# A change to a kernel

A Trainium2 kernel in raw Bass. Each change is traced through the code before it is run; then its result is given, and at the end why.

## The inputs

From the reference program:

~~~python
D_MODEL = 2048
BATCH = 1
SEQ = 256
DEPTH = 1
CHUNK = 64
QBLOCK = 128
EPS = 1e-6
MLA_HEADS = 8
MLA_NOPE = 128
MLA_ROPE = 64
MLA_V = 128
MLA_QK = MLA_NOPE + MLA_ROPE
Q_LORA = 512
KV_LORA = 256
ROPE_THETA = 10000.0
DSA_HEADS = 8
DSA_HD = 128
IDX_HEADS = 16
IDX_HD = 64
DSA_TOPK = 256
REL_BUCKETS = 32
REL_MAX_DIST = 128
PEER_HEADS = 8
PEER_NKEYS = 128
PEER_EXPERTS = PEER_NKEYS * PEER_NKEYS
PEER_DKEY = 256
PEER_TOPK = 16
MIX_WIDTH = MLA_HEADS * MLA_V + DSA_HEADS * DSA_HD
IN_SPLITS = (Q_LORA, KV_LORA, MLA_ROPE,
             DSA_HEADS * DSA_HD, DSA_HEADS * DSA_HD, DSA_HEADS * DSA_HD,
             IDX_HEADS * IDX_HD, IDX_HD, IDX_HEADS)
IN_WIDTH = sum(IN_SPLITS)
IN_OFFSETS = tuple(int(o) for o in np.cumsum(IN_SPLITS)[:-1])
kernel_name = "hybrid_mla_dsa_peer_block"
_drawn_inputs = setup_inputs
def setup_inputs(seed: int = 0) -> dict:
    key = jax.random.key(seed)
    ks = jax.random.split(key, 20)
    f32 = jnp.float32
    def nrm(k, shape, scale):
        return jax.random.normal(k, shape, f32) * scale
    def gain(k, shape):
        return 1.0 + 0.01 * jax.random.normal(k, shape, f32)
    return {
        "x": nrm(ks[0], (BATCH, SEQ, D_MODEL), 1.0),
        "g_attn": gain(ks[1], (DEPTH, D_MODEL)),
        "w_in": nrm(ks[2], (DEPTH, D_MODEL, IN_WIDTH), D_MODEL ** -0.5),
        "g_cq": gain(ks[3], (DEPTH, Q_LORA)),
        "g_ckv": gain(ks[4], (DEPTH, KV_LORA)),
        "w_uq": nrm(ks[5], (DEPTH, Q_LORA, MLA_HEADS * MLA_QK), Q_LORA ** -0.5),
        "w_ukv": nrm(ks[6], (DEPTH, KV_LORA, MLA_HEADS * (MLA_NOPE + MLA_V)), KV_LORA ** -0.5),
        "g_mla_q": gain(ks[7], (DEPTH, MLA_QK)),
        "g_mla_k": gain(ks[8], (DEPTH, MLA_QK)),
        "g_dsa_q": gain(ks[9], (DEPTH, DSA_HD)),
        "g_dsa_k": gain(ks[10], (DEPTH, DSA_HD)),
        "rel_bias": nrm(ks[11], (REL_BUCKETS, DSA_HEADS), 0.5),
        "w_o": nrm(ks[12], (DEPTH, MIX_WIDTH, D_MODEL), MIX_WIDTH ** -0.5),
        "g_ffn": gain(ks[13], (DEPTH, D_MODEL)),
        "w_pq": nrm(ks[14], (DEPTH, D_MODEL, PEER_HEADS * PEER_DKEY), D_MODEL ** -0.5),
        "sub_keys": nrm(ks[15], (DEPTH, PEER_HEADS, 2, PEER_NKEYS, PEER_DKEY // 2), (PEER_DKEY // 2) ** -0.5),
        "u_tab": nrm(ks[16], (DEPTH, PEER_EXPERTS, D_MODEL), D_MODEL ** -0.5),
        "v_tab": nrm(ks[17], (DEPTH, PEER_EXPERTS, D_MODEL), PEER_HEADS ** -0.5),
    }
def setup_inputs(seed=0):
    import zlib
    import numpy as np
    out = dict(_drawn_inputs(seed))
    spreads = {}
    factors = {'g_cq': 8.0,
     'g_ckv': 7.848,
     'g_mla_q': 8.0,
     'g_mla_k': 8.0,
     'g_dsa_q': 41.918,
     'g_dsa_k': 42.111,
     'g_ffn': 24.16,
     'rel_bias': 6.302}
    for name, (base, spread) in spreads.items():
        noise = np.random.default_rng([zlib.crc32(name.encode()), seed]).standard_normal(out[name].shape)
        drawn = base * np.exp(spread * noise) if base else spread * noise
        out[name] = __import__('jax').numpy.asarray(drawn.astype(out[name].dtype))
    for name, factor in factors.items():
        out[name] = (out[name] * factor).astype(out[name].dtype)
    return out
~~~

## The kernel

This version passes the check below. Parts that the changes do not touch are left out, as marked.

~~~python
import math
from contextlib import ExitStack
import concourse.bass as bass
import numpy as np
from concourse import mybir
def build_block(nc, io):
    F32 = mybir.dt.float32
    F32R = mybir.dt.float32r
    U32 = mybir.dt.uint32
    BF16 = mybir.dt.bfloat16
    ALU = mybir.AluOpType
    ACT = mybir.ActivationFunctionType
    AX = mybir.AxisListType.X
    ds = bass.ds
    P = 128
    SEQ, D = io["x"].shape
    TT = SEQ // P
    KD = D // P
    IN_W = io["w_in"].shape[1]
    QL, CKV, ROPE = 512, 256, 64
    NH, NOPE, HD = 8, 128, 128
# ... lines 22 to 24 left out
    TOPK, NKEY = 16, 128
# ... lines 26 to 35 left out
    UNIT = 1024
# ... lines 37 to 44 left out
    XW = D // NX
# ... lines 46 to 49 left out
    N_DN = SEQ - P
    NRING, NROW = 4, 6
    N_PICK = NH * TOPK
# ... lines 53 to 57 left out
    with ExitStack() as ctx:
        def sb(name, shape, dt=F32):
            return ctx.enter_context(nc.sbuf_tensor(name, shape, dt))
        def sem(name):
            return ctx.enter_context(nc.semaphore(name))
# ... lines 63 to 73 left out
        acts = sb("acts", [P, NKEY * SEQ])
# ... lines 75 to 79 left out
        ident = sb("ident", [P, P])
# ... lines 81 to 87 left out
        ps = ctx.enter_context(nc.psum_tensor("ps", [P, 8, 512], F32))
# ... lines 89 to 130 left out
        A_HF = NKEY * N_DN
        A_HS = A_HF + KD * N_DN
        A_ACC = A_HS + D
        A_ROW = A_ACC + D
        A_SCORE = A_ROW + 2 * D
        A_LIST = A_SCORE + TT * D
        A_TK = NKEY * SEQ - HOT
        assert A_LIST + 4 * NKEY <= A_TK
        hF = region(A_HF, KD * N_DN).rearrange("p (k t) -> p k t", k=KD)
        hs = region(A_HS, D)
        acc = region(A_ACC, D)
        row = [region(A_ROW + D * i, D) for i in range(2)] + [late[:, (2 + i) * D:(3 + i) * D] for i in range(4)]
        x2 = [acc, region(A_WU, D)]
# ... lines 144 to 147 left out
        subk = region(A_SUBK, 16 * NKEY).rearrange("p (c n) -> p c n", c=16)
        expert_no, used_sum = region(A_LIST, NKEY), region(A_LIST + NKEY, NKEY)
        unit_rows, value_rows = region(A_LIST + 2 * NKEY, NKEY).bitcast(U32), region(A_LIST + 3 * NKEY, N_PICK).bitcast(U32)
        ring = [raw_all[:, 2 * UNIT * i:2 * UNIT * i + 2 * UNIT] for i in range(2)] + [late[:, 2 * UNIT * i:2 * UNIT * i + 2 * UNIT] for i in range(2)]
        first_units = [region(2 * UNIT * i, 2 * UNIT) for i in range(2)]
        idx = sel[:, 0:N_PICK].bitcast(U32)
        w_sp = sel[:, N_PICK:2 * N_PICK]
        a_sel = sel[:, 2 * N_PICK:3 * N_PICK]
        assert A_TK + 1504 <= NKEY * SEQ
        A_ONES = FIRST_G * N_DN
# ... lines 158 to 163 left out
        pair16 = lambda at: region(A_TK + 1280 + at, 32).rearrange("p (f j) -> p f j", f=2)
# ... lines 165 to 167 left out
        hot0 = [at[:, 0:8 * P].rearrange("p (t f n) -> p t f n", t=4, f=2) for at in (hot_a, hot_b)]
        hot1 = [at[:, 8 * P:HOT].rearrange("p (t n) -> p t n", t=4) for at in (hot_a, hot_b)]
        gate_part = [gate_hi[:, :].bitcast(F32), slotT[:, 2, :]]
        assert A_TK <= NKEY * SEQ - HOT
        def gate_sums(par):
            return ps[:, 4 + 2 * par:6 + 2 * par, :].rearrange("p b (t f e) -> p (b t) f e", t=2, f=2)
        acts_c = [region(N_DN * c, N_DN) for c in range(NKEY)]
        acts_e = region(0, NKEY * N_DN).rearrange("p (e t) -> p e t", t=N_DN)
        x_rest, o_rest = region(0, D), region(D, D)
        outT = region(2 * D, KD * N_DN).rearrange("p (k t) -> p k t", k=KD)
# ... lines 178 to 187 left out
        raw_ready = [sem(f"raw_ready{i}") for i in range(NRAW)]
        hi_done, lo_done, piece_used = sem("hi_done"), sem("lo_done"), sem("piece_used")
        xT_in = [sem(f"xT_in{i}") for i in range(KD // 2)]
        x_in = [sem(f"x_in{i}") for i in range(NX)]
        const_in, gain_in, mask_in, wu_in = sem("const_in"), sem("gain_in"), sem("mask_in"), sem("wu_in")
        hot_in, vec_mm, vec_ready, vec_out, bias_in = sem("hot_in"), sem("vec_mm"), sem("vec_ready"), sem("vec_out"), sem("bias_in")
        x_back, subk_in, x2_done, x2_stored, x2_back = sem("x_back"), sem("subk_in"), sem("x2_done"), sem("x2_stored"), sem("x2_back")
        x_sq, x_sum, x_root, rs_ready, diag_done = sem("x_sq"), sem("x_sum"), sem("x_root"), sem("rs_ready"), sem("diag_done")
        xT_mm, hThi_done, hTlo_done = sem("xT_mm"), sem("hThi_done"), sem("hTlo_done")
        proj_done, c_root, cn_done = sem("proj_done"), sem("c_root"), sem("cn_done")
        side_mm, side_done = sem("side_mm"), sem("side_done")
        sq_done, ss_done, h_root, tok_ready, acc_done = sem("sq_done"), sem("ss_done"), sem("h_root"), sem("tok_ready"), sem("acc_done")
        first_hi, first_lo = sem("first_hi"), sem("first_lo")
        logit_mm, logit_done, exp_done, prob_done = sem("logit_mm"), sem("logit_done"), sem("exp_done"), sem("prob_done")
        pT_mm, pT_done, y_mm, yhi_done, ylo_done = sem("pT_mm"), sem("pT_done"), sem("y_mm"), sem("yhi_done"), sem("ylo_done")
        qr_done, score_mm, score_done = sem("qr_done"), sem("score_mm"), sem("score_done")
        head_step, slot_ready, cexp_done, slot_done = sem("head_step"), sem("slot_ready"), sem("cexp_done"), sem("slot_done")
        slotT_mm, slotT_done, ones_set, applied = sem("slotT_mm"), sem("slotT_done"), sem("ones_set"), sem("applied")
        gelu_done, hot_eq, hot_done, gate_mm, low_out, gated = sem("gelu_done"), sem("hot_eq"), sem("hot_done"), sem("gate_mm"), sem("low_out"), sem("gated")
        unit_in = [sem(f"unit_in{i}") for i in range(NRING)]
        first_in = [sem(f"first_in{i}") for i in range(2)]
        value_in = [sem(f"value_in{i}") for i in range(NRING)]
# ... lines 210 to 215 stand in the diff
        out_ready, out_sent = sem("out_ready"), sem("out_sent")
        dve_chain, act_chain = sem("dve_chain"), sem("act_chain")
        JOBS = [(g, pr, b) for g in range(2) for pr in range(NH // 2) for b in range(TT)]
        kv_h = [kv[b].rearrange("p (h d) -> p h d", h=NH) for b in range(TT)]
        qm_h = [qm[b].rearrange("p (h d) -> p h d", h=NH) for b in range(TT)]
        def head_blocks(src, off, g):
            return [src[:, off + 128 * (4 * g + i):off + 128 * (4 * g + i) + 128] for i in range(4)]
        def nope_blocks(src, g):
            return [src[:, 4 * g + i, 0:NOPE] for i in range(4)]
        W_IN_ORDER = [0, 1, 7, 8, 9, 2, 3, 4, 5, 6]
        SLOTS = 8 * (N_IN - 2) + 16
        LATENT_T = {2: (0, 1, 2, 3), 3: (4, 5)}
# ... lines 228 to 235 left out
        for b, slots in ((0, (18, 19, 20)), (1, (21, 24, 22))):
            t = slice(b * P, b * P + P)
# ... lines 238 to 242 left out
        for b, slot_no in ((0, 26), (1, 28)):
            t = slice(b * P, b * P + P)
# ... lines 245 to 247 left out
        for b in range(TT):
            t = slice(b * P, b * P + P)
# ... lines 250 to 265 left out
        N_EARLY = sum(g[0] < DOTS_AT for g in groups)
        SIDE_DOT = SIDE_T + N_EARLY
        SIDE_T2 = SIDE_DOT + DOTS
        SIDE_END = SIDE_T2 + len(groups) - N_EARLY
        def side_bank(x):
            return 4 + x % 4
        NT = 4
        def norm_bank(k):
            return 4 + k % NT
# ... lines 275 to 287 stand in the diff
            if g < 2:
# ... lines 289 to 296 stand in the diff
        @block.sync
        def _(sp):
            def load(u, j, src):
                if not (isinstance(u, int) and u < NRAW):
                    sp.wait_ge(lo_done, u * 2 - 2 * (NRAW - 1))
                dst = raw[j % NRAW][:, 0:src.free_size()]
                if len(src.shape) == 3:
                    dst = dst.rearrange("p (k n) -> p k n", k=src.shape[1])
                sp.dma_start(dst, src).then_inc(raw_ready[j % NRAW], 16)
            win = io["w_in"].rearrange("(k p) n -> p k n", p=P)
            for n in range(8):
                k = slice(2 * n, 2 * n + 2)
                if n:
                    sp.dma_start(xT[:, k, :], io["xT"][:, k, :]).then_inc(xT_in[n], 16)
                load(n, n, win[:, k, 0:512])
            sp.dma_start(ident[:, :], io["ident"]).then_inc(const_in, 16)
            sp.dma_start(eps[:, :], io["eps"]).then_inc(const_in, 16)
            for j in range(8):
                load(8 + j, j, win[:, 2 * j:2 * j + 2, 512:1024])
            with sp.Fori(7, N_IN - 1) as n:
                for j in range(8):
                    load(n * 8 + (j - 40), j, win[:, 2 * j:2 * j + 2, ds(n * 512, 512)])
            for j in range(8):
                load(32 + j, j, win[:, 2 * j:2 * j + 2, 512 * (N_IN - 1):IN_W])
            with sp.Fori(2, 7) as n:
                for j in range(8):
                    load(n * 8 + (24 + j), j, win[:, 2 * j:2 * j + 2, ds(n * 512, 512)])
            wo = io["w_o"].rearrange("(k p) n -> p k n", p=P)
            for group in range(2):
                with sp.Fori(0, D // 512) as n:
                    for j in range(4):
                        k = 8 * group + 2 * j
                        load(n * 4 + (B_WO + 16 * group + j), j, wo[:, k:k + 2, ds(n * 512, 512)])
            def u_unit(v):
                return io["u_tab"][ds(v * P, P), :]
            with sp.Fori(0, U_PQ // 8) as i:
                for j in range(4):
                    load(i * 4 + (B_PQ + j), j, io["w_pq"][ds(i * (4 * P) + j * P, P), :])
            sp.wait_ge(piece_used, 2 * B_PQ + 2)
            for j in range(2):
                sp.dma_start(first_units[j], u_unit(j)).then_inc(first_in[j], 16)
            with sp.Fori(U_PQ // 8, U_PQ // 4) as i:
                for j in range(4):
                    load(i * 4 + (B_PQ + j), j, io["w_pq"][ds(i * (4 * P) + j * P, P), :])
            for j in range(2):
                sp.wait_ge(lo_done, 2 * (B_U + 2 * j + 1) - 2 * (NRAW - 1))
                sp.dma_start(ring[j], u_unit(NRING + j)).then_inc(unit_in[j], 16)
            sp.wait_ge(piece_used, 2 * B_U)
            for j in range(2, NRING):
                sp.dma_start(ring[j], u_unit(j)).then_inc(unit_in[j], 16)
            sp.wait_ge(unit_used, 3)
            sp.dma_start(ring[2], u_unit(NRING + 2)).then_inc(unit_in[2], 16)
            with sp.Fori(2, NKEY // NRING) as i:
                for j in range(0, NRING, 2):
                    sp.wait_ge(unit_used, i * NRING + (j + 1 - NRING))
                    sp.dma_start(ring[j], u_unit(i * NRING + j)).then_inc(unit_in[j], 16)
            def v_unit(u):
                sp.wait_ge(unit_used, NKEY + u + 1 - NRING)
                sp.dma_start(ring[u % NRING], io["v_tab"][u * P:u * P + P, :]).then_inc(unit_in[u % NRING], 16)
            for u in (0, 2, *range(NRING, V_FULL)):
                v_unit(u)
            sp.wait_ge(x2_stored, 16)
            for n in range(4):
                sp.wait_ge(unit_used, NKEY + 24 + 16 * n)
                cols = slice(512 * n, 512 * n + 512)
                sp.dma_start(x_rest[:, cols], io["x2_scratch"][:, cols]).then_inc(x2_back, 16)
            sp.wait_ge(row_used, 2 * N_PICK)
            sp.dma_start(io["out"][0:P, :], acc).then_inc(out_sent, 16)
            for n in range(4):
                sp.wait_ge(out_ready, 2 * n + 2)
                cols = slice(n * 512, n * 512 + 512)
                sp.dma_start(io["out"][P:SEQ, cols], o_rest[:, cols]).then_inc(out_sent, 16)
            sp.wait_ge(out_sent, 16 * 5)
            sp.wait_ge(x2_stored, 16)
            sp.wait_ge(vec_out, 16)
        @block.gpsimd
        def _(pool):
            pool.dma_start(acts[0:32, A_BIAS:A_BIAS + 512], io["bucket_hot"]).then_inc(hot_in, 16)
            pool.dma_start(acts[0:32, A_BIAS + 512:A_BIAS + 520], io["rel_bias"]).then_inc(hot_in, 16)
            pool.wait_ge(piece_used, 1)
            pool.dma_start(iota[:, :], io["iota"]).then_inc(mask_in, 16)
            pool.dma_start(early[:, 1280:1408], io["rope_tab"]).then_inc(mask_in, 16)
            pool.dma_start(early[:, 512:1024], io["chunk_mask"]).then_inc(mask_in, 16)
            pool.dma_start(early[:, 1408:1536], io["rope_gain"].to_broadcast([P, 128])).then_inc(mask_in, 16)
            x_cols, x_rows = acts[:, 0:TT * D].rearrange("p (b d) -> p b d", b=TT), io["x"].rearrange("(b p) d -> p b d", p=P)
            for n in range(NX):
                pool.wait_ge(piece_used, 2 * n + 2)
                cols = slice(n * XW, n * XW + XW)
                pool.dma_start(x_cols[:, :, cols], x_rows[:, :, cols]).then_inc(x_in[n], 16)
# ... lines 386 to 391 left out
            pool.dma_start(io["bias_scratch"], acts[0:8, A_VEC:A_VEC + 512].unsqueeze(1).to_broadcast([8, SKEW, 512])).then_inc(vec_out, 16)
            pool.wait_ge(vec_out, 16)
            for b in range(TT):
                for p in range(0, P, SKEW):
                    first = SEQ - 1 - b * P - p
                    src = bass.AP(io["bias_scratch"].tensor, first, [[511, SKEW], [512 * SKEW, NH], [1, SEQ]])
# ... lines 398 to 403 left out
            pool.dma_start(row[1], io["g_row"].to_broadcast([P, D])).then_inc(gain_row_in, 16)
# ... lines 405 to 407 left out
            def gather(r):
                kind, n = ROWS[r]
# ... lines 410 to 417 left out
                if r >= NROW:
                    pool.wait_ge(row_used, r + 1 - NROW)
                if kind == "u":
                    pool.indirect_dma_start(row[r % NROW], None, io["u_rows"], bass.IndirectOffsetOnAxis(ap=idx[:, n:n + 1], axis=0)).then_inc(row_in[r % NROW], 16)
                else:
                    pool.indirect_dma_start(row[r % NROW], None, io["v_tab"], bass.IndirectOffsetOnAxis(ap=value_rows[:, n:n + 1], axis=0),
                                            bounds_check=LAST_ROW, oob_is_err=False).then_inc(row_in[r % NROW], 16)
            def gathers(first, end):
                for r in range(first, end):
                    gather(r)
            gathers(0, NROW)
            pool.wait_ge(score_done, 2 * NH)
            pool.wait_ge(x2_stored, 16)
            pool.memset(region(A_ONES, NKEY * N_DN - A_ONES), 1.0).then_inc(ones_set, 1)
            gathers(NROW, ROWS_U)
            done = ROWS_U
            for u in range(V_FULL, NKEY):
                for k, (first, end) in enumerate(UNIT_GROUPS):
                    if u == first:
                        pool.wait_ge(unit_ready, k + 1)
                pool.wait_ge(unit_used, NKEY + u + 1 - NRING)
                pool.indirect_dma_start(ring[u % NRING], None, io["v_tab"], bass.IndirectOffsetOnAxis(ap=unit_rows[:, u:u + 1], axis=0),
                                        bounds_check=LAST_ROW, oob_is_err=False).then_inc(value_in[u % NRING], 16)
                end = ROWS_U + (len(ROWS) - ROWS_U) * (u + 1 - V_FULL) // (NKEY - V_FULL)
# ... lines 442 to 444 left out
        def _(act):
# ... lines 446 to 451 left out
            def split_hi(u, j, w=PIECE):
                act.wait_ge(raw_ready[j % NRAW], (u - j % NRAW) * (16 // NRAW) + 16)
                for half in range(2):
                    if not (isinstance(u, int) and 2 * u + half < NPART):
                        act.wait_ge(piece_used, u * 2 + (half + 1 - NPART))
                    nc.scalar.activation(whi[(2 * j + half) % NPART][:, 0:w], raw[j % NRAW][:, half * w:half * w + w], ACT.Copy).then_inc(hi_done, 1)
            def norm_square(nth, xs, junk_to, b, n):
# ... lines 459 to 462 left out
                cols = slice(n * XW, n * XW + XW)
                nc.scalar.activation(junk_to[b][:, cols], xs[b][:, cols], ACT.Square, accum_out=ss_part[:, b, n:n + 1]).then_inc(x_sq, 1)
# ... lines 465 to 491 left out
            def exps(j):
                S = P * (JOBS[j][2] + 1)
# ... lines 494 to 499 left out
            def probT_out(j):
                S = P * (JOBS[j][2] + 1)
# ... lines 502 to 504 left out
                nc.scalar.activation(probT[j % 2][:, 0:2 * S], ps[:, 6, 0:2 * S], ACT.Copy).then_inc(pT_done, 1)
            def y_out(j):
# ... lines 507 to 510 left out
                nc.scalar.activation(dst, ps[:, 7, 0:256].rearrange("p (h t) -> p h t", h=2), ACT.Copy).then_inc(yhi_done, 1)
# ... lines 512 to 530 left out
            for s in range(SLOTS):
                split_hi(16 + s, s, width(W_IN_ORDER[s // 8 + 2]) if s < 8 * (N_IN - 2) else PIECE)
                if s in FIRST_AT:
                    for k in range(2 * FIRST_AT.index(s), 2 * FIRST_AT.index(s) + 2):
                        act.wait_ge(piece_used, 16 * (N_IN - 1) + k + 1)
                        nc.scalar.activation(hT_hi[:, k, :], y_first[:, k, :], ACT.Copy).then_inc(first_hi, 1)
# ... lines 537 to 571 left out
                for c in range(2 * (s - 1 - DOTS_AT), 2 * (s - 1 - DOTS_AT) + 2):
                    if 0 <= c < DOTS:
                        S = P * (c // (IH // 2) + 1)
# ... lines 575 to 613 left out
            def queries_out(c):
                act.wait_ge(piece_used, 2 * (B_PQ + PQ_UNITS.index((c, 1))) + 2)
                nc.scalar.activation(qr[:, c, :], ps[:, c % 2, 0:SEQ], ACT.Copy).then_inc(qr_done, 1)
            def scores_out(hp):
                for b in range(TT):
                    g = TT * hp + b
                    act.wait_ge(score_mm, g + 1)
                    nc.scalar.activation(score[b][:, 2 * hp:2 * hp + 2, :], ps[:, 2 + g % 4, 0:2 * P].rearrange("p (c n) -> p c n", c=2),
                                         ACT.Copy, scale=rs_x[:, b:b + 1]).then_inc(score_done, 1)
# ... lines 623 to 632 left out
            scores_out(NH - 1)
            act.wait_ge(x2_stored, 16)
            def gelu(c):
# ... lines 636 to 641 left out
                nc.scalar.activation(dst, ps[:, c % 4, 0:N_DN], ACT.Gelu).then_inc(gelu_done, 1)
            def hot_scale(g):
                act.wait_ge(hot_eq, g + 1)
                hot = hot0[g % 2]
                for k in range(4):
                    t = 4 * g + k
                    nc.scalar.activation(hot[:, k, 0, :], hot[:, k, 1, :].bitcast(F32), ACT.Copy, scale=gate_part[0][:, t:t + 1]).then_inc(hot_done, 1)
                act.wait_ge(hot_done, 8 * g + 4)
                for k in range(4):
                    t = 4 * g + k
                    nc.scalar.activation(hot[:, k, 1, :], hot[:, k, 1, :].bitcast(F32), ACT.Copy, scale=gate_part[1][:, t:t + 1]).then_inc(hot_done, 1)
            def gate_low_out(g):
# ... lines 654 to 656 left out
                nc.scalar.activation(gate_low[:, :].rearrange("p (t e) -> p t e", t=4), gate_sums(g % 2)[:, :, 1, :], ACT.Copy).then_inc(low_out, 1)
            def row_gelu(h):
                act.wait_ge(row_used, U_LAST[h] + 1)
                cols = slice(TOPK * h, TOPK * h + TOPK)
                nc.scalar.activation(a_sel[:, cols], a_sel[:, cols], ACT.Gelu).then_inc(a_done, 1)
            scale_after = {group_chunk(g) - 1: g for g in range(N_GRP)}
            low_after = {group_chunk(g): g for g in range(N_GRP)}
            def odd_unit(c):
                act.wait_ge(unit_used, c + 1 - NRING)
                src = io["u_tab"] if c < NKEY else io["v_tab"]
                act.dma_start(ring[c % NRING], src[c % NKEY * P:c % NKEY * P + P, :]).then_inc(unit_in[c % NRING], 16)
            for c in range(NKEY):
# ... lines 669 to 671 left out
                if c == FIRST_G - 4:
                    act.wait_ge(slot_ready, TT * NH)
# ... lines 674 to 676 left out
                if c in scale_after:
                    hot_scale(scale_after[c])
                for h in range(NH):
                    if c == WEIGH_AT.get(h):
                        row_gelu(h)
            def units_used(first, end):
                for u in range(first, end):
                    if u >= V_FULL + 12:
# ... lines 685 to 690 stand in the diff
                units_used(first, end)
            for h in range(NH):
# ... lines 693 to 700 stand in the diff
            links = [0]
            V = nc.vector
            def link(*ins):
                for i in ins:
                    i.then_inc(dve_chain, 1)
                links[0] += len(ins)
                dve.wait_ge(dve_chain, links[0])
            def split_lo(u, j, w=PIECE):
                for half in range(2):
# ... lines 710 to 715 left out
            def norm_sum(nth):
                dve.wait_ge(x_sq, 2 * NX * (nth + 1))
                V.tensor_reduce(ss_x, ss_part, AX, ALU.add).then_inc(x_sum, 1)
# ... lines 719 to 721 left out
            def norm_lo(nth, gain, k):
                dve.wait_ge(hThi_done, nth * KD + k + 1)
                V.scalar_tensor_tensor(hT_lo[:, k, :], norm_chunk(nth, k), gains[:, gain + k:gain + k + 1],
                                       hT_hi[:, k, :].bitcast(F32), ALU.mult, ALU.subtract).then_inc(hTlo_done, 1)
# ... lines 726 to 729 left out
            for u in range(16):
                split_lo(u, u)
                for k in range(2 * u + 2, min(2 * u + 4, KD)):
                    norm_lo(0, G_ATTN, k)
                if u == 9:
                    dve.wait_ge(vec_mm, 1)
                    V.tensor_copy(acts[0:8, A_VEC:A_VEC + 512], ps[0:8, 7, :]).then_inc(vec_ready, 1)
# ... lines 737 to 740 left out
            def per_head(b, kind, n):
                return rs_h[:, b, kind, :].unsqueeze(2).to_broadcast([P, NH, n])
            tmp = [rope_tmp[i].rearrange("p (h c) -> p h c", h=NH) for i in range(4)]
            half = ROPE // 2
            TURNS = ((0, 0), (1, 1), (0, 1), (1, 0))
            def rope_products(b):
                q = qm_h[b][:, :, NOPE:QK]
                k = proj[b][:, O_KR:O_KR + ROPE]
                link(V.tensor_tensor(q, q, rope_gain[:, 0, :].unsqueeze(1).to_broadcast([P, NH, ROPE]), ALU.mult),
                     V.tensor_tensor(k, k, rope_gain[:, 1, :], ALU.mult))
                link(*[V.tensor_tensor(tmp[i], q[:, :, part * half:part * half + half],
                                       rope_tab[:, f, b, :].unsqueeze(1).to_broadcast([P, NH, half]), ALU.mult) for i, (part, f) in enumerate(TURNS)])
            def rotated_queries(b):
                qp = qpad.rearrange("p (a r d) -> p a r d", r=2, d=128)
                ops = []
                for r in range(2):
                    t4 = [t.rearrange("p (a r) c -> p a r c", r=2)[:, :, r, :] for t in tmp]
                    ops.append(V.tensor_tensor(qp[:, :, r, r * ROPE:r * ROPE + half], t4[0], t4[1], ALU.subtract))
                    ops.append(V.tensor_tensor(qp[:, :, r, r * ROPE + half:r * ROPE + ROPE], t4[2], t4[3], ALU.add))
                link(*ops)
            def rotated_keys(b):
                k, kt, rot = proj[b][:, O_KR:O_KR + ROPE], rope_tmp[0], rope_tmp[4]
                link(*[V.tensor_tensor(kt[:, i * half:i * half + half], k[:, part * half:part * half + half], rope_tab[:, f, b, :], ALU.mult)
                       for i, (part, f) in enumerate(TURNS)])
                link(V.tensor_tensor(rot[:, 0:half], kt[:, 0:half], kt[:, half:2 * half], ALU.subtract),
                     V.tensor_tensor(rot[:, half:ROPE], kt[:, 2 * half:3 * half], kt[:, 3 * half:4 * half], ALU.add))
                V.tensor_tensor(krot.rearrange("p (h d) -> p h d", h=NH), rot.unsqueeze(1).to_broadcast([P, NH, ROPE]), per_head(b, 1, ROPE), ALU.mult).then_inc(tok_ready, 1)
            def score_keys(c):
                b, pr = c // (IH // 2), c % (IH // 2)
                S = P * (b + 1)
                acc = work[b][:, 0:S]
                dve.wait_ge(side_done, SIDE_DOT + c + 1)
                for r in range(2):
# ... lines 774 to 776 left out
                    if h:
                        ins = V.scalar_tensor_tensor(acc, dot, w, acc, ALU.mult, ALU.add)
                    else:
                        ins = V.tensor_scalar(acc, dot, w, None, ALU.mult)
# ... lines 781 to 790 left out
            def logits(j):
                g, pr, b = JOBS[j]
                S = P * (b + 1)
# ... lines 794 to 797 left out
                for hh in range(2):
                    h = 2 * pr + hh
                    add = bias[b][:, h, 0:S] if g else chunk_mask[:, b, 0:S]
# ... lines 801 to 804 left out
            def normalise(j):
                S = P * (JOBS[j][2] + 1)
# ... lines 807 to 818 left out
            def residual(i):
# ... lines 820 to 825 left out
                for b in range(TT):
                    cols = x2[b][:, n * 512:n * 512 + 512]
                    V.tensor_tensor(cols, ps[:, 2 * (i % 2) + b, :], cols, ALU.add).then_inc(x2_done, 1)
            for s in range(SLOTS):
# ... lines 830 to 834 left out
                if s == 2:
                    dve.wait_ge(c_root, 2)
                    link(V.reciprocal(rs_c, rs_c))
                    for b in range(TT):
                        V.tensor_scalar(proj[b][:, O_CQ:O_CQ + QL], proj[b][:, O_CQ:O_CQ + QL], rs_c[:, b:b + 1], None, ALU.mult).then_inc(cn_done, 1)
                        V.tensor_scalar(proj[b][:, O_CKV:O_CKV + CKV], proj[b][:, O_CKV:O_CKV + CKV], rs_c[:, 2 + b:3 + b], None, ALU.mult).then_inc(cn_done, 1)
                if s == 4:
                    dve.wait_ge(mask_in, 64)
                for b in range(TT):
                    if s == ROOT_AT[b]:
                        dve.wait_ge(sq_done, 16 * (b + 1))
                        V.tensor_scalar(ss_h[:, b, 1, :], ss_h[:, b, 1, :], ss_kr[:, b:b + 1], None, ALU.add).then_inc(ss_done, 1)
                    if s == ROOT_AT[b] + 1:
# ... lines 848 to 851 left out
                        V.tensor_tensor(kn, kn, per_head(b, 1, NOPE), ALU.mult).then_inc(tok_ready, 1)
# ... lines 853 to 880 left out
                if 0 <= turn - 4 * TT < TT:
                    b = turn - 4 * TT
                    S = P * (b + 1)
# ... lines 884 to 891 left out
                if s in (ROOT2_AT, ROOT2_AT + 1):
                    b = s - ROOT2_AT
                    kd = proj[b][:, O_KD:O_VD].rearrange("p (h d) -> p h d", h=NH)
                    V.tensor_tensor(kd, kd, per_head(b, 3, HD), ALU.mult).then_inc(tok_ready, 1)
                for j, at in enumerate(JOB_AT):
                    if s == at + 1:
                        logits(j)
                for j, at in enumerate(JOB_AT):
                    if s == at + 2:
                        normalise(j)
                for j, at in enumerate(JOB_AT):
                    if s == at + 4 and JOBS[j][0]:
# ... lines 904 to 927 left out
            V.tensor_scalar(diag, ident[:, :], rs_x[:, 1:2], None, ALU.mult).then_inc(diag_done, 1)
            for k in range(0, KD, 4):
                V.tensor_tensor(hF[:, k:k + 4, :], hT_hi[:, k:k + 4, P:SEQ].bitcast(F32), hT_lo[:, k:k + 4, P:SEQ].bitcast(F32),
                                ALU.add).then_inc(hF_raw, 1)
# ... lines 932 to 936 left out
            for k in range(0, KD, 4):
                V.tensor_tensor(hF[:, k:k + 4, :], hF[:, k:k + 4, :], rs_row.unsqueeze(1).to_broadcast([P, 4, N_DN]), ALU.mult).then_inc(hF_done, 1)
# ... lines 939 to 943 left out
            def top_k(b, hp, between=lambda: None):
                i = NH * b + hp
# ... lines 946 to 959 left out
                step(V.tensor_copy(top_i, top_iu),
                     V.tensor_tensor(cand.rearrange("p (i j) -> p i j", i=TOPK), top_v[:, 0, :].unsqueeze(2).to_broadcast([P, TOPK, TOPK]),
                                     top_v[:, 1, :].unsqueeze(1).to_broadcast([P, TOPK, TOPK]), ALU.add))
# ... lines 963 to 975 left out
                between()
                step(V.tensor_tensor(pick, c_digit.unsqueeze(3).to_broadcast([P, 2, TOPK, TOPK]),
                                     iota[:, 0:TOPK].unsqueeze(1).unsqueeze(1).to_broadcast([P, 2, TOPK, TOPK]), ALU.is_equal))
                between()
                step(V.tensor_tensor(pick, pick, top_i.unsqueeze(2).to_broadcast([P, 2, TOPK, TOPK]), ALU.mult))
                between()
                for f in range(2):
                    V.tensor_reduce(slot[:, f, to:to + TOPK], pick[:, f], AX, ALU.add)
# ... lines 984 to 999 stand in the diff
                cols = slice(TOPK * h, TOPK * h + TOPK)
                link(V.tensor_tensor(w_sp[:, cols], a_sel[:, cols], w_sp[:, cols], ALU.mult))
                link(V.tensor_scalar(a_sel[:, cols], w_sp[:, cols], 0.0, SKIP, ALU.is_equal, ALU.mult))
                V.tensor_tensor(value_rows[:, cols], a_sel[:, cols], idx[:, cols], ALU.add).then_inc(value_ready, 1)
            def list_units(k):
                first, end = UNIT_GROUPS[k]
                dve.wait_ge(expert_in, 16)
                dve.wait_ge(used_done, end - V_FULL)
                link(V.tensor_scalar(used_sum[:, first:end], used_sum[:, first:end], 0.0, SKIP, ALU.is_equal, ALU.mult))
                V.tensor_tensor(unit_rows[:, first:end], used_sum[:, first:end], expert_no[:, first:end], ALU.add).then_inc(unit_ready, 1)
# ... lines 1010 to 1014 left out
            def row_numbers(h):
                cols = slice(TOPK * h, TOPK * h + TOPK)
                V.scalar_tensor_tensor(idx[:, cols], slot[:, 0, cols], float(NKEY), slot[:, 1, cols], ALU.mult, ALU.add).then_inc(idx_ready, 1)
# ... lines 1018 to 1025 left out
            V.scalar_tensor_tensor(hs, x2[0], rs_x[:, 0:1], row[1], ALU.mult, ALU.mult).then_inc(hs_ready, 1)
            dve.wait_ge(hs_ready, 1)
            for hp in range(N_AHEAD, NH):
                top_k(0, hp)
                row_numbers(hp)
                next_row(2)
            for hp in range(NH):
                top_k(1, hp)
                next_row(2)
            next_row(2)
# ... lines 1036 to 1043 left out
            def gate(g):
                if g == 0:
                    dve.wait_ge(ones_set, 1)
                    dve.wait_ge(gelu_done, FIRST_G)
# ... lines 1048 to 1053 left out
                link(V.tensor_tensor(low, low, gate_sums(g % 2)[:, :, 0, :], ALU.add))
                V.tensor_tensor(a, a, low, ALU.mult).then_inc(gated, 1)
                gates_made[0] += 1
            def apply(c):
                dve.wait_ge(gelu_done, c + 1)
# ... lines 1059 to 1062 left out
                V.tensor_tensor(acts_c[c], acts_c[c], gelu_buf[c % 2], ALU.mult).then_inc(applied, 1)
# ... lines 1064 to 1066 left out
            link(V.tensor_reduce(gate_sum[:, 0, :], gates, AX, ALU.add))
            link(V.reciprocal(gate_sum[:, 1, :], gate_sum[:, 0, :]))
            V.tensor_tensor(gates, gates, gate_sum[:, 1, :].unsqueeze(2).to_broadcast([P, TT * NH, TOPK]), ALU.mult).then_inc(slot_done, 1)
            dve.wait_ge(slot_done, 1)
            V.tensor_copy(w_sp, slot[:, 2, 0:N_PICK]).then_inc(gsp_ready, 1)
            next_row(2)
# ... lines 1073 to 1081 left out
            next_row()
# ... lines 1083 to 1085 left out
            next_row()
            gate(1)
            g = 2
            for c in range(FIRST_G + 4, NKEY):
# ... lines 1090 to 1094 left out
                    g += 1
                apply(c - 1)
                if c % 8 in (1, 4, 6):
                    next_row()
                if c == 102:
                    weigh(0)
                    weigh(1)
            assert g == N_GRP
            apply(NKEY - 1)
# ... lines 1104 to 1122 stand in the diff
            def norm_transpose(k):
                if k >= NT:
                    pe.wait_ge(hTlo_done, KD + k + 1 - NT)
                for b in range(TT):
                    ins = nc.tensor.transpose(ps[:, norm_bank(k), b * P:b * P + P], x2[b][:, k * P:k * P + P], ident[:, :])
                ins.then_inc(xT_mm, 1)
            def norm_transposes(group):
                pe.wait_ge(x2_done, 2 * (NX + group + 1))
                for k in range(4 * group, 4 * group + 4):
                    norm_transpose(k)
            def tall_unit(u, j, k0, par, w, start, stop):
                for kk in range(2):
# ... lines 1135 to 1137 left out
                    t = [slice(b * P, b * P + P) for b in range(TT)]
                    for b in range(TT):
                        mm(out[b], hT_hi[:, k, t[b]], whi[part][:, 0:w], start=start and kk == 0, stop=False)
                    for b in range(TT):
                        mm(out[b], hT_lo[:, k, t[b]], whi[part][:, 0:w], start=False, stop=False)
                    pe.wait_ge(lo_done, u * 2 + (kk + 1))
                    for b in range(TT):
                        ins = mm(out[b], hT_hi[:, k, t[b]], wlo[part][:, 0:w], start=False, stop=stop and kk == 1)
# ... lines 1146 to 1150 left out
            def up_projection(g):
# ... lines 1152 to 1158 left out
                for k in range(ks):
                    ins = mm(ps[:, bank, :], src[:, k, b * P:b * P + P], w[:, k, :], start=k == 0, stop=k == ks - 1)
                ins.then_inc(side_mm, 1)
            def indexer_dots(c):
                b, pr = c // (IH // 2), c % (IH // 2)
                S = P * (b + 1)
# ... lines 1165 to 1167 left out
                for r in range(2):
                    ins = mm(ps[:, bank, r * S:r * S + S], qiT[:, pr, b * P:b * P + P], kiT[:, r, 0:S], start=True, stop=True)
                ins.then_inc(side_mm, 1)
            def products(j):
                g, pr, b = JOBS[j]
                S = P * (b + 1)
                t = slice(b * P, b * P + P)
# ... lines 1175 to 1178 left out
                for hh in range(2):
                    h = 2 * pr + hh
                    out = ps[:, 4 + j % 2, hh * S:hh * S + S]
                    if g == 0:
                        mm(out, qTn[:, h, t], kTn[:, h, 0:S], start=True, stop=False)
                        ins = mm(out, qTr[:, h, t], kTr[:, pr, 0:S], start=False, stop=True)
                    else:
                        ins = mm(out, qdT[:, h, t], kdT[:, h, 0:S], start=True, stop=True)
                ins.then_inc(logit_mm, 1)
            def prob_transpose(j):
# ... lines 1189 to 1191 left out
                for i in range(2 * (JOBS[j][2] + 1)):
                    ins = nc.tensor.transpose(ps[:, 6, i * P:i * P + P], logit[j % 2][:, i * P:i * P + P], ident[:, :])
# ... lines 1194 to 1217 left out
            mm(ps[0:8, 7, :], acts[0:32, A_BIAS + 512:A_BIAS + 520], acts[0:32, A_BIAS:A_BIAS + 512], start=True, stop=True).then_inc(vec_mm, 1)
# ... lines 1219 to 1276 left out
            def wide_piece(pair, r, half):
# ... lines 1278 to 1281 left out
                for kk in range(4):
                    k = 8 * part + 4 * half + kk
                    w = slice(kk * P, kk * P + P)
                    mm(out, whi[piece % NPART][:, w], hT_hi[:, k, :], start=k == 0, stop=False)
                    mm(out, whi[piece % NPART][:, w], hT_lo[:, k, :], start=False, stop=False)
                pe.wait_ge(lo_done, 2 * B_PQ + piece + 1)
                for kk in range(4):
                    k = 8 * part + 4 * half + kk
                    ins = mm(out, wlo[piece % NPART][:, kk * P:kk * P + P], hT_hi[:, k, :], start=False, stop=k == KD - 1)
                ins.then_inc(piece_used, 1)
            def spread_rs():
                pe.wait_ge(diag_done, 1)
                mm(ps[:, 6, 0:P], ones, diag, start=True, stop=True).then_inc(rs_mm, 1)
            def head_scores(hp):
                pe.wait_ge(qr_done, 2 * hp + 2)
                for b in range(TT):
# ... lines 1298 to 1300 left out
                    for i in range(2):
                        c = 2 * hp + i
                        ins = mm(ps[:, 2 + g % 4, i * P:i * P + P], qr[:, c, b * P:b * P + P], subk[:, c, :], start=True, stop=True)
                    ins.then_inc(score_mm, 1)
            pe.wait_ge(x2_done, 2 * (2 * NX - 1))
            for pair in range(NH):
                for r in range(4):
                    if pair and r < 2:
                        pe.wait_ge(qr_done, 2 * pair + r - 1)
                    for half in range(2):
                        if not pair:
                            pe.wait_ge(hTlo_done, KD + 8 * (r // 2) + 4 * half + 4)
# ... lines 1313 to 1320 left out
            head_scores(NH - 1)
            pe.wait_ge(hF_done, 4)
            def u_chunk(i, q):
                if not (isinstance(i, int) and i == 0):
                    pe.wait_ge(gelu_done, i * 4 + (q - 3))
                elif q == 2:
                    pe.wait_ge(score_done, 2 * NH)
# ... lines 1328 to 1332 left out
                unit = first_units[q] if early_unit else ring[q]
                for k in range(KD):
                    ins = mm(ps[:, q, 0:N_DN], unit[:, k * P:k * P + P], hF[:, k, :], start=k == 0, stop=k == KD - 1)
                ins.then_inc(unit_used, 1)
            def slot_transposes():
                pe.wait_ge(slot_done, 1)
                for f in range(3):
                    ins = nc.tensor.transpose(ps[:, 7, f * P:f * P + P], slot[:, f, P:SEQ], ident[:, :])
                ins.then_inc(slotT_mm, 1)
            def gate_group(g, par, first):
                if not first:
                    pe.wait_ge(gated, g - 1)
                pe.wait_ge(hot_done, g * 8 + 8)
                for k in range(4):
                    at = 2 * P * (k % 2)
                    ins = mm(ps[:, 4 + 2 * par + k // 2, at:at + 2 * P], hot1[par][:, k, :], hot0[par][:, k].rearrange("p f n -> p (f n)"), start=True, stop=True)
# ... lines 1349 to 1355 left out
            slot_transposes()
            for q in range(4):
                u_chunk(FG, q)
                if q >= 2:
                    gate_group(q - 2, q - 2, True)
            with pe.Fori(FG + 1, NKEY // 4) as i:
                for q in range(4):
                    u_chunk(i, q)
                    if q % 2 == 0:
                        gate_group(i * 2 + (q // 2 - 2 * FG), q // 2, False)
            pe.wait_ge(gated, N_GRP)
# ... lines 1367 to 1373 stand in the diff
                    pe.wait_ge(unit_in[q], i * 16 + (16 * NKEY // NRING + (16 if q >= 2 else 0)))
# ... lines 1375 to 1389 stand in the diff
            pe.wait_ge(applied, NKEY - FIRST_G)
            for q in range(1, 4):
                v_chunk(0, q)
            for i in range(1, V_FULL // NRING):
                for q in range(4):
                    v_chunk(i, q)
            with pe.Fori(V_FULL // NRING, NKEY // 4 - 1) as i:
                for q in range(4):
                    v_chunk(i, q)
            for q in range(4):
                v_chunk(NKEY // 4 - 1, q, last=q == 3)
            for p in range(KD // 2 - 2, KD // 2):
                out_transposes(p)
    return nc
def t5_bucket_of_distance(rel):
    n = np.abs(rel)
    nf = np.maximum(n, 1).astype(np.float32)
    large = 8 + (np.log(nf / np.float32(8)) / np.float32(math.log(16)) * np.float32(8)).astype(np.int32)
    return np.where(rel > 0, 16, 0) + np.where(n < 8, n, np.minimum(large, 15))
def shape_constants(seq):
    half, chunk, tiles = 32, 64, seq // 128
    pos = np.arange(seq)
    freqs = np.float32(10000.0) ** (np.float32(-2.0) * np.arange(half, dtype=np.float32) / np.float32(2 * half))
    ang = pos.astype(np.float32)[:, None] * freqs[None, :]
    rope = np.stack([np.cos(ang), np.sin(ang)]).reshape(2, tiles, 128, half).transpose(2, 0, 1, 3).reshape(128, -1)
# ... lines 1415 to 1418 left out
    made = {
        "ident": np.eye(128), "iota": np.tile(np.arange(128), (128, 1)), "eps": np.full((128, 1), 1e-6),
# ... lines 1421 to 1453 left out
~~~

## The check

Each version is built for the chip and then run in the instruction-level simulator with its race detector on. The run must end, and the outputs must be finite and agree with the reference within bounds. A version can fail by a data race, a semaphore race, a deadlock, NaN or inf, wrong values, a read of memory that it has not written, or a refusal by the build. The simulator fills memory that was never written with NaN and refuses most reads of bytes that still belong to an earlier tile. The race detector takes semaphore waits and drains, with what follows from them, as order. Queue order serves between TensorE's matmuls and transposes, except in the row-tile case below; on another engine it does not order a compute instruction's write after an earlier compute instruction's read, whatever the distance. It also counts as data races, when nothing orders them, two engines on one PSUM bank and 32-partition quadrant, reads included; two matmuls from different row tiles of one tiling mode into one bank and quadrant; and two Pool instructions in which different Q7 cores both read or both write the same 16 partitions, the cores being counted from each operand's start partition. A wait on an engine's compute instruction covers its earlier compute instructions. Most reads of SBUF or PSUM bytes last written under another tensor's name are refused, padding included.

## Change 1, to the kernel above

~~~diff
--- before.py
+++ after.py
@@ -210,6 +210,7 @@
         row_in = [sem(f"row_in{i}") for i in range(NROW)]
         unit_used, row_used = sem("unit_used"), sem("row_used")
         hF_done, rs_mm, rs_row_done, hF_raw, gain_row_in, hs_ready, idx_ready = sem("hF_done"), sem("rs_mm"), sem("rs_row_done"), sem("hF_raw"), sem("gain_row_in"), sem("hs_ready"), sem("idx_ready")
+        hs_moved = sem("hs_moved")
         warm_set, gsp_ready, a_done, value_ready = sem("warm_set"), sem("gsp_ready"), sem("a_done"), sem("value_ready")
         expert_in, used_done, unit_ready = sem("expert_in"), sem("used_done"), sem("unit_ready")
         pair_mm, outT_done, outT_mm = sem("pair_mm"), sem("outT_done"), sem("outT_mm")
@@ -275,13 +276,14 @@
         def norm_chunk(nth, k):
             return ps[:, norm_bank(k), 0:SEQ] if nth else xT[:, k, :]
         N_AHEAD = 3
-        U_FIRST = 48
+        U_FIRST = N_PICK
         ROWS = [("u", n) for n in range(U_FIRST)]
         for n in range(U_FIRST, N_PICK):
             ROWS += [("u", n), ("v", n - U_FIRST)]
         ROWS += [("v", n) for n in range(N_PICK - U_FIRST, N_PICK)]
         U_LAST = [ROWS.index(("u", TOPK * h + TOPK - 1)) for h in range(NH)]
         ROWS_U = 58
+        V_ROW = [ROWS.index(("v", n)) for n in (0, N_PICK - 1)]
         WEIGH_AT = {0: 100, 1: 100, 2: 125}
         UNIT_GROUPS = [(V_FULL, 24), (24, 64), (64, NKEY)]
         def group_chunk(g):
@@ -289,8 +291,9 @@
                 return FIRST_G + 2 + g
             return FIRST_G + 2 * g
         PQ_UNITS = [(2 * (u // 4) + u % 2, u // 2 % 2) for u in range(U_PQ)]
-        def pair_bank(p):
-            return (p + 4) % 8
+        def pair_out(p):
+            return ps[:, 4 + p // 2, 256 * (p % 2):256 * (p % 2) + 256]
+        held = ps[:, 0:4, :].rearrange("p b n -> p (b n)")
         block = ctx.enter_context(nc.Block())
         def width(n):
             return LAST_W if isinstance(n, int) and n == N_IN - 1 else 512
@@ -685,6 +688,9 @@
                         act.wait_ge(used_done, u - V_FULL - 11)
                     at = P * (u % 12)
                     nc.scalar.activation(early[:, at:at + P], acts_c[u], ACT.Abs, accum_out=used_sum[:, u:u + 1]).then_inc(used_done, 1)
+            act.wait_ge(gelu_done, NKEY)
+            for n in range(4):
+                nc.scalar.activation(ps[:, n, :], hs[:, 512 * n:512 * n + 512], ACT.Copy).then_inc(hs_moved, 1)
             act.wait_ge(applied, NKEY - FIRST_G)
             act.wait_ge(gated, N_GRP)
             for first, end in UNIT_GROUPS:
@@ -693,8 +699,8 @@
                 if h not in WEIGH_AT:
                     row_gelu(h)
             for p in range(KD // 2):
-                act.wait_ge(pair_mm, p + 1)
-                nc.scalar.activation(outT[:, 2 * p:2 * p + 2, :], ps[:, pair_bank(p), 0:2 * N_DN].rearrange("p (k t) -> p k t", k=2),
+                act.wait_ge(pair_mm, p // 2 + 1)
+                nc.scalar.activation(outT[:, 2 * p:2 * p + 2, :], pair_out(p).rearrange("p (k t) -> p k t", k=2),
                                      ACT.Copy).then_inc(outT_done, 1)
         @block.vector
         def _(dve):
@@ -984,16 +990,16 @@
                 V.tensor_scalar(slot[:, 2, to:to + TOPK], c_v, c_v[:, 0:1], None, ALU.subtract).then_inc(slot_ready, 1)
                 dve.wait_ge(slot_ready, i + 1)
             rows_done = [0]
-            def next_row(count=1):
+            def next_row(count=1, moved=False):
                 for r in range(rows_done[0], rows_done[0] + count):
                     kind, n = ROWS[r]
                     dve.wait_ge(row_in[r % NROW], 16 * (r // NROW + 1))
                     if kind == "u":
-                        V.scalar_tensor_tensor(row[r % NROW], row[r % NROW], 1.0, hs, ALU.mult, ALU.mult,
+                        V.scalar_tensor_tensor(row[r % NROW], row[r % NROW], 1.0, held if moved else hs, ALU.mult, ALU.mult,
                                                accum_out=a_sel[:, n:n + 1]).then_inc(row_used, 1)
                     else:
                         dve.wait_ge(row_used, r)
-                        V.scalar_tensor_tensor(acc, row[r % NROW], w_sp[:, n:n + 1], acc, ALU.mult, ALU.add).then_inc(row_used, 1)
+                        V.scalar_tensor_tensor(acc if r == V_ROW[1] else held, row[r % NROW], w_sp[:, n:n + 1], acc if r == V_ROW[0] else held, ALU.mult, ALU.add).then_inc(row_used, 1)
                     rows_done[0] += 1
             def weigh(h):
                 dve.wait_ge(a_done, h + 1)
@@ -1104,19 +1110,20 @@
             next_row(3)
             list_units(0)
             weigh(2)
-            next_row(8)
+            dve.wait_ge(hs_moved, 4)
+            next_row(8, True)
             list_units(1)
-            next_row(14)
+            next_row(14, True)
             list_units(2)
             for h in range(3, NH):
-                next_row(U_LAST[h] + 13 - rows_done[0])
+                next_row(U_LAST[h] + 1 - rows_done[0] + (5 if h < NH - 1 else 0), True)
                 weigh(h)
             next_row(len(ROWS) - rows_done[0])
             dve.wait_ge(x2_back, 64)
             for p in range(KD // 2):
                 dve.wait_ge(outT_mm, p + 1)
                 cols = slice(256 * p, 256 * p + 256)
-                V.tensor_tensor(o_rest[:, cols], ps[:, pair_bank(p), 0:256], x_rest[:, cols], ALU.add).then_inc(out_ready, 1)
+                V.tensor_tensor(o_rest[:, cols], pair_out(p), x_rest[:, cols], ALU.add).then_inc(out_ready, 1)
         @block.tensor
         def _(pe):
             mm = nc.tensor.matmul
@@ -1367,7 +1374,7 @@
             def out_transposes(p):
                 pe.wait_ge(outT_done, p + 1)
                 for k in range(2):
-                    ins = nc.tensor.transpose(ps[:, pair_bank(p), P * k:P * k + P], outT[:, 2 * p + k, :], ident[:, :])
+                    ins = nc.tensor.transpose(pair_out(p)[:, P * k:P * k + P], outT[:, 2 * p + k, :], ident[:, :])
                 ins.then_inc(outT_mm, 1)
             def v_chunk(i, q, first=False, last=False):
                 if isinstance(i, int) and i < V_FULL // NRING:
@@ -1375,15 +1382,13 @@
                 else:
                     pe.wait_ge(value_in[q], i * 16 + (16 - 16 * (V_FULL // NRING)))
                 for k in range(KD):
-                    if first and k == 8:
-                        pe.wait_ge(gelu_done, NKEY)
                     at = N_DN * (k % 2)
-                    ins = mm(ps[:, pair_bank(k // 2), at:at + N_DN], ring[q][:, k * P:k * P + P], acts[:, ds(i * (4 * N_DN) + q * N_DN, N_DN)],
-                             start=first and k % 2 == 0, stop=last and k % 2 == 1)
-                    if last and k % 2:
+                    ins = mm(pair_out(k // 2)[:, at:at + N_DN], ring[q][:, k * P:k * P + P], acts[:, ds(i * (4 * N_DN) + q * N_DN, N_DN)],
+                             start=first and k % 4 == 0, stop=last and k % 4 == 3)
+                    if last and k % 4 == 3:
                         ins.then_inc(pair_mm, 1)
-                        if k >= 5:
-                            out_transposes(k // 2 - 2)
+                    if last and k % 2 and k >= 5:
+                        out_transposes(k // 2 - 2)
                 if not last:
                     ins.then_inc(unit_used, 1)
             v_chunk(0, 0, first=True)
~~~

### Trace

1. The diff, hunk by hunk.
- New semaphore `hs_moved`.
- `U_FIRST` goes from 48 to 128: `ROWS` becomes u0..u127, then v0..v127. `U_LAST[h]` = 16h+15.
- `V_ROW` = [128, 255].
- `pair_bank` becomes `pair_out(p)`: bank 4+p//2, columns 256·(p%2) to +256. `held` is banks 0-3, viewed as [128, 2048].
- ScalarE copies `hs` into banks 0-3 after `gelu_done >= NKEY` and increments `hs_moved`.
- The ScalarE `outT` copies wait `pair_mm >= p//2+1` and read `pair_out(p)`.
- `next_row`: u rows may read `held`; v rows accumulate in `held`, reading `acc` first and writing it last.
- VectorE waits `hs_moved >= 4`; row counts change; the final adds read `pair_out(p)`.
- `out_transposes` writes `pair_out(p)`.
- `v_chunk`: the `gelu_done` wait goes, start and stop go by k%4, `pair_mm` counts once per bank, transposes stay at odd k >= 5.

2. The last chunk on TensorE, `v_chunk(31, 3, last=True)`. With SEQ = 256, N_DN = 128 and KD = 16. Matmul k writes bank 4+k//4. `pair_mm` reaches 1 at k=3, 2 at k=7, 3 at k=11, 4 at k=15. `out_transposes(p)` follows k = 5, 7, 9, 11, 13, 15 for p = 0..5, and p = 6, 7 follow the loop. Can TensorE wait on itself? p=0 needs `outT_done >= 1`, so `pair_mm >= 1`, given at k=3. p=2 (k=9) needs copy 2, so `pair_mm >= 2`, given at k=7. p=4 (k=13) needs 3, given at k=11. p=5 (k=15) also needs 3. p=7 needs 4. Every increment precedes its dependent wait, so this chain has no cycle.

3. Bank 4 between ScalarE and TensorE. ScalarE runs `act.wait_ge(pair_mm, p // 2 + 1)` and then the copy. For p=0 and p=1 the wait value is 1 both times, so copy 0 (bank 4, columns 0-255) and copy 1 (bank 4, columns 256-511) are released together at k=3. TensorE runs `pe.wait_ge(outT_done, p + 1)`; for p=0 that is 1, met by copy 0 alone. It then writes two transposes into `pair_out(0)`, bank 4 columns 0-255, all 128 partitions. What orders copy 1 against these transposes? Copy 1 waits only for `pair_mm >= 1`, which fired before them. The transposes wait only for copy 0, which is earlier than copy 1 and does not cover it. The one other wait in `v_chunk`, on `value_in`, comes before k=0. The Trainium skill, "PSUM — Partial Sum Buffer", states that two engines on one bank and quadrant collide even at disjoint columns. The bytes differ, the bank and all four quadrants are shared, and no semaphore stands between them: a ScalarE read against a TensorE write. Before the change each p had a bank to itself, which is what made `outT_done >= p+1` enough.

4. The same pattern in the other banks. p=2 transposes wait `outT_done >= 3` while copy 3 reads bank 5 after `pair_mm >= 2` only. p=4 waits 5 against copy 5 in bank 6. p=6 waits 7 against copy 7 in bank 7. Four unordered pairs follow, fixed by the wait values and not by timing.

5. Bank 4 between VectorE and the others. The add for p=0 waits `outT_mm >= 1` and reads bank 4 columns 0-255. The p=1 transposes write bank 4 columns 256-511 after `outT_done >= 2`, with no wait on `out_ready`. The add waits for the p=0 transposes only. This is a second unordered pair, VectorE read against TensorE write, and copy 1 on ScalarE is equally unordered against that add. It repeats for p = 2, 4, 6.

6. Accumulation flags. In `v_chunk(0, 0, first=True)`, k=0 starts bank 4 and clears its bits; k=1, 2, 3 write columns 128, 256, 384 with clear bits and overwrite. The column ranges are disjoint, the idiom the same PSUM page gives as working. In the last chunk a transpose into bank 4+p//2 comes after that bank's last matmul: p=0 at k=5 after k=3, p=2 at k=9 after k=7, p=4 at k=13 after k=11. The sums survive.

7. The removed `gelu_done` wait. It guarded banks 0-3 at k=8. The v matmuls now touch banks 4-7 only, last read by the gate work, and `pe.wait_ge(gated, N_GRP)` precedes them. The wait had nothing left to guard.

8. The `hs` copies. Banks 0-3 were last written by `u_chunk` and read by `gelu`. `act.wait_ge(gelu_done, NKEY)` covers the last gelu, whose own wait on TensorE is in lines left out. The output is fp32, legal for a ScalarE write. `hs` is written by VectorE under `hs_ready`; `row_gelu` waits `row_used >= U_LAST[h]+1` earlier on ScalarE, and those rows follow `dve.wait_ge(hs_ready, 1)`. The read is ordered, and VectorE reads `held` only after `hs_moved >= 4`.

9. `held` as an operand. It is 2048 fp32 per partition over four banks of the same tensor `ps`; the Trainium skill, "Advanced Engine Details and Errata", says one instruction may read several banks on trn2. Each instruction has one PSUM tensor input at most: `row` and `w_sp` are SBUF. Row 128 reads `acc`, writes `held`, and waits `row_used >= 128`, which covers all u rows that read `held`. Rows 129-254 update `held` in place after `row_used >= r`. Row 255 writes `acc`, and the store waits `row_used >= 256`. That chain holds together.

10. Row counts. For h=3 the target is 63+1+5 = 69 rows, then 85, 101, 117, and 128 for h=7, so no v row runs before `weigh(7)`. The running count before h=3 depends on lines left out; with about 40 rows before `weigh(2)` (at least 48 are needed by `row_gelu(2)`, so the true figure is 48 or more) plus 22, it may already pass 69, which gives an empty range and no harm. The gather waits on `value_ready` and `idx_ready` are also left out. Pool interleaves rows with unit gathers: v row 128 is gathered after unit waits on `unit_used`, and needs `weigh` results that depend on `row_gelu(3..7)`, which need only u rows gathered earlier. No cycle appears in the printed lines.

11. Weighing. Steps 3 to 5 give bank conflicts that no wait closes on any schedule, first between ScalarE's copy 1 and TensorE's p=0 transposes in bank 4. A deadlock in the reordered gathers or a refusal of the four-bank output would come earlier, but the printed lines show neither. The forecast is a data race on PSUM bank 4 in the last `v_chunk`.

Verdict before the run: it fails with a data race (chance of passing: 4 in 100).

### Result

The version failed with a data race.

~~~text
PsumBankConflict: PSUM bank conflict (core 0): PE WRITE(ps) and the earlier Activation READ(ps) both use PSUM bank 4, partitions 0-31, and nothing orders them: the earlier instruction is Activation instruction #1218 and engine PE is only synchronized with Activation instructions through #1217.
Prior Instruction I-4693 : ACT Activation wait:S[pair_mm]>=1 out=[dt.float32@acts_set+4352:[[32768, 128], [1, 256]]] in=[dt.float32@ps_set+2304:[[4096, 128], [1, 256]], 0, 1, 0] func=ActivationFunctionType.Copy  update:S[outT_done]++1
Current Instruction I-11782 :  PE Matmult wait:S[outT_done]>=1 out=[dt.float32@ps_set+2048:[[4096, 128], [1, 128]]] in=[dt.float32@ident_set:[[128, 128], [1, 128]], dt.float32@acts_set+4096:[[32768, 128], [1, 128]]] start_tensor_calc=True stop_tensor_calc=True is_transpose=True tile_size=(128, 128) tile_position=(0, 0) 
~~~

## Trying a fix

Steps 3 and 4 found this. Prior I-4693 is ScalarE's copy for p=1: ps offset 2304 is bank 4, column 256. Current I-11782 is the p=0 transpose at 2048; its `outT_done` wait of 1 reaches #1217, not #1218. Step 5's VectorE add against the p=1 transposes is the same slip. Both handshakes must count a whole bank.

~~~diff
--- before.py
+++ after.py
@@ -1122,5 +1122,5 @@
             dve.wait_ge(x2_back, 64)
             for p in range(KD // 2):
-                dve.wait_ge(outT_mm, p + 1)
+                dve.wait_ge(outT_mm, 2 * (p // 2) + 2)
                 cols = slice(256 * p, 256 * p + 256)
                 V.tensor_tensor(o_rest[:, cols], pair_out(p), x_rest[:, cols], ALU.add).then_inc(out_ready, 1)
@@ -1373,5 +1373,5 @@
             pe.wait_ge(gated, N_GRP)
             def out_transposes(p):
-                pe.wait_ge(outT_done, p + 1)
+                pe.wait_ge(outT_done, 2 * (p // 2) + 2)
                 for k in range(2):
                     ins = nc.tensor.transpose(pair_out(p)[:, P * k:P * k + P], outT[:, 2 * p + k, :], ident[:, :])
~~~

Each bank now passes from matmuls to both copies, then both transposes, then both adds, so three engines meet there only in order. The larger counts 2, 4, 6, 8 need `pair_mm` 1, 2, 3, 4, raised at k=3, 7, 11, 15, before the transposes at k=5, 9, 13 and after the loop: no cycle. The remaining risk is a fault hidden behind the first one, in the `held` rows or the reordered gathers with their left-out waits. Chance of passing: 85 in 100.

The patched version passed the check.

The run confirms that the patched version passes with bank-sized counts in both handshakes; it was not run on a chip. Neither edit was run alone, so the `outT_mm` half rests on the code. The patch cures the fault. It removes the overlap of a bank's first transposes with its second copy, and of its first add with its second copy and second transposes. Those overlaps were the fault. `held` and the two-per-bank packing stay.

## Why change 1 failed

The rule comes from the Trainium skill, "PSUM — Partial Sum Buffer": two engines on one bank and quadrant need a semaphore between them, even at disjoint columns. `pe.wait_ge(outT_done, p + 1)` stands in the original kernel too, where `pair_bank(p)` gave each p its own bank. A chip would be harmed if the accesses overlap in time: that page reports status 1004 and wrong read data.

The trace in hindsight. Step 3 decided it, naming the exact pair that was reported. Step 10 has one false figure: "about 40 rows before `weigh(2)`". `weigh(2)` needs `row_gelu(2)`, hence `row_used >= 48`, so the count is at least 48, as the step then concedes. With 8 + 14 more it is at least 70, so passing 69 is certain rather than possible. Step 10 also errs on v row 128: it is v0, and its index `value_rows[:, 0:1]` is written by `weigh(0)`, which rests on `row_gelu(0)`, not on `row_gelu(3..7)`. The wait in front of that gather is in lines left out. Steps 8 and 10 rested in part on left-out waits. The patched version keeps the four-bank `held` and the row order, so its pass settles step 11's doubts on deadlock and refusal for the build and simulator. The other pairs of steps 4 and 5 follow from the wait values, but no message reports them.

To carry over. When a change packs two PSUM outputs that each had a bank into halves of one bank, recheck every wait that hands one half to another engine. On each 32-partition quadrant of the bank, every access must be ordered before or after every access by another engine, whichever half's columns that one touches.
